# A change to a kernel

A Trainium2 kernel in Tile. Each change is traced through the code before it is run; then its result is given, and at the end why.

## The inputs

From the reference program:

~~~python
D_MODEL = 1024
BATCH = 1
SEQ = 512
DEPTH = 2
MEM_LEN = 256
HEAD_DIM = 64
N_SB_HEADS = 8
N_FOX_HEADS = 8
N_MEM_HEADS = 4
MEM_HEAD_DIM = 128
SB_W = N_SB_HEADS * HEAD_DIM
FOX_W = N_FOX_HEADS * HEAD_DIM
MEM_W = N_MEM_HEADS * MEM_HEAD_DIM
N_BRANCH = 3
IN_W = 3 * SB_W + 3 * FOX_W + N_FOX_HEADS + MEM_W
D_FF = ((8 * D_MODEL // 3 + 127) // 128) * 128
Q_BLOCK = 128
RMS_EPS = 1e-6
kernel_name = 'hybrid_sb_fox_mem_macaron'
_drawn_inputs = setup_inputs
def setup_inputs(seed: int = 0) -> dict:
    key = jax.random.key(seed)
    ks = jax.random.split(key, 32)
    L = DEPTH
    def w(k, shape, fan_in):
        return jax.random.normal(k, shape, jnp.float32) * (fan_in ** -0.5)
    def gain(k, shape):
        return 1.0 + 0.05 * jax.random.normal(k, shape, jnp.float32)
    return {
        'x': jax.random.normal(ks[0], (BATCH, SEQ, D_MODEL), jnp.float32),
        'mem': jax.random.normal(ks[1], (BATCH, MEM_LEN, D_MODEL), jnp.float32),
        'ffn1_pre_g': gain(ks[2], (L, D_MODEL)),
        'ffn1_post_g': gain(ks[3], (L, D_MODEL)),
        'ffn1_w_gate': w(ks[4], (L, D_MODEL, D_FF), D_MODEL),
        'ffn1_w_up': w(ks[5], (L, D_MODEL, D_FF), D_MODEL),
        'ffn1_w_down': w(ks[6], (L, D_FF, D_MODEL), D_FF),
        'mix_pre_g': gain(ks[7], (L, D_MODEL)),
        'mix_post_g': gain(ks[8], (L, D_MODEL)),
        'w_in': w(ks[9], (L, D_MODEL, IN_W), D_MODEL),
        'b_forget': 2.0 + 0.5 * jax.random.normal(ks[10], (L, N_FOX_HEADS), jnp.float32),
        'mem_norm_g': gain(ks[11], (D_MODEL,)),
        'w_mem_kv': w(ks[12], (L, D_MODEL, 2 * MEM_W), D_MODEL),
        'w_gate': w(ks[13], (L, D_MODEL, N_BRANCH * D_MODEL), D_MODEL),
        'b_gate': 0.02 * jax.random.normal(ks[14], (L, N_BRANCH * D_MODEL), jnp.float32),
        'w_br_sb': w(ks[15], (L, SB_W, D_MODEL), SB_W),
        'w_br_fox': w(ks[16], (L, FOX_W, D_MODEL), FOX_W),
        'w_br_mem': w(ks[17], (L, MEM_W, D_MODEL), MEM_W),
        'w_out': w(ks[18], (L, D_MODEL, D_MODEL), D_MODEL),
        'ffn2_pre_g': gain(ks[19], (L, D_MODEL)),
        'ffn2_post_g': gain(ks[20], (L, D_MODEL)),
        'ffn2_w_gate': w(ks[21], (L, D_MODEL, D_FF), D_MODEL),
        'ffn2_w_up': w(ks[22], (L, D_MODEL, D_FF), D_MODEL),
        'ffn2_w_down': w(ks[23], (L, D_FF, D_MODEL), D_FF),
    }
def setup_inputs(seed=0):
    import zlib
    import numpy as np
    out = dict(_drawn_inputs(seed))
    spreads = {}
    factors = {'mem_norm_g': 5.854, 'b_gate': 7.169}
    for name, (base, spread) in spreads.items():
        noise = np.random.default_rng([zlib.crc32(name.encode()), seed]).standard_normal(out[name].shape)
        drawn = base * np.exp(spread * noise) if base else spread * noise
        out[name] = __import__('jax').numpy.asarray(drawn.astype(out[name].dtype))
    for name, factor in factors.items():
        out[name] = (out[name] * factor).astype(out[name].dtype)
    return out
~~~

## The kernel

This version passes the check below. Parts that the changes do not touch are left out, as marked.

~~~python
import itertools
from contextlib import ExitStack, contextmanager
import concourse.bass as bass
import concourse.tile as tile
from concourse import mybir
from concourse.masks import make_identity
from concourse._compat import with_exitstack
F32 = mybir.dt.float32
F32R = mybir.dt.float32r
BF16 = mybir.dt.bfloat16
U16 = mybir.dt.uint16
AF = mybir.ActivationFunctionType
ALU = mybir.AluOpType
AX = mybir.AxisListType
PSUM = bass.MemoryType.PSUM
P = 128
EPS = 1e-6
@with_exitstack
def kernel_body(
    ctx: ExitStack,
    tc: tile.TileContext,
    x: bass.AP,
# ... lines 23 to 46 left out
):
    nc = tc.nc
    _, S, D = x.shape
    M = mem.shape[1]
    L = w_in.shape[0]
    NT = S // P
    ND = D // P
    MT = M // P
    HD = 64
    NP = 4
    NH = 8
    HEAD_ROWS = ((slice(0, HD), slice(HD, P), 0), (slice(HD, P), slice(0, HD), 1))
    NMH = 4
    NF = 22
    FC = 8
    NC = 2
    TRI = (0, 512, 896, 1152)
    TRIW = 1280
    QLO = (0, 128, 256, 256)
    cst = ctx.enter_context(tc.tile_pool(name="cst", bufs=1))
    sb = ctx.enter_context(tc.tile_pool(name="sb", bufs=1))
    ps = ctx.enter_context(tc.tile_pool(name="ps", bufs=1, space=PSUM))
    nc.scalar.preload_act_table_set("natural_log_exp_and_others")
    ident = cst.tile([P, P], F32, name="ident")
    make_identity(nc, ident)
    ident16 = cst.tile([P, P], BF16, name="ident16")
    eps_t = cst.tile([P, 1], F32, name="eps_t")
    nc.vector.memset(eps_t[:], D * EPS)
    one_t = cst.tile([P, 1], F32, name="one_t")
    nc.vector.memset(one_t[:], 1.0)
    causal16 = cst.tile([P, P], BF16, name="causal16")
    sel = cst.tile([104, NH], F32, name="sel")
    def tmp(name):
        return sb.tile([P, S], F32, tag="f32t", bufs=5, name=name)
    BUFS = {"u": 2, "v": 6, "q": 2, "k": 2, "o": 8, "tri": 2, "raw": 2, "rs": 1, "cs": 1, "wh": 4, "wl": 4, "f": 4}
    def stile(shape, tag, name, dt=F32R):
        return sb.tile(shape, dt, tag=tag, bufs=BUFS[tag], name=name)
    def blk(tag, name):
        return stile([P, 2, S], tag, name)
    def pbank(tag, name):
        return ps.tile([P, S], F32, tag=tag, bufs=4, name=name)
    gain_srcs = (ffn1_pre_g, ffn1_post_g, mix_pre_g, mix_post_g, ffn2_pre_g, ffn2_post_g)
    memg = cst.tile([P, ND], F32, name="memg")
    nbgate = cst.tile([P, L, 3 * ND], F32, name="nbgate")
    bgate = cst.tile([P, L, 3 * ND], F32, name="bgate")
    bfor = cst.tile([NH, L], F32, name="bfor")
    def vectors():
        vecs, n = tmp("vecs"), L * 3 * ND
        nc.gpsimd.dma_start(vecs[0:ND, 0:P], mem_norm_g.rearrange("(d p) -> d p", p=P))
        nc.gpsimd.dma_start(vecs[0:n, P:2 * P], b_gate.rearrange("l (d p) -> (l d) p", p=P))
        yield 0.0
        pt = pbank("z", "vecs_t")
        nc.tensor.transpose(pt[:, 0:ND], vecs[0:ND, 0:P], ident[0:ND, 0:ND])
        nc.tensor.transpose(pt[:, P:P + n], vecs[0:n, P:2 * P], ident[0:n, 0:n])
        nc.scalar.copy(memg[:], pt[:, 0:ND])
        nc.scalar.copy(bgate[:].rearrange("p l d -> p (l d)"), pt[:, P:P + n])
        nc.scalar.mul(nbgate[:].rearrange("p l d -> p (l d)"), pt[:, P:P + n], -1.0)
        yield 0.2
    def gain_row(i, l, tag, name):
        t = stile([P, D], tag, name, F32)
        nc.sync.dma_start(t[:], gain_srcs[i][l:l + 1, :].broadcast_to([P, D]))
        return t
# ... lines 109 to 124 left out
    def in_order(*engines):
# ... lines 126 to 131 left out
        for e in engines:
            prev = next((i for i in reversed(traced[:at]) if i.engine == e.engine), None)
            for i in traced[at:]:
                if i.engine == e.engine:
                    if prev is not None:
                        tc.add_manual_dep(i, prev.name, nosync, reason="in_order")
                    prev = i
    HALVES = (slice(0, S // 2), slice(S // 2, S))
    FULL = slice(0, S)
    def split(h_ap, l_ap, src, scale=None, later=False):
# ... lines 142 to 147 left out
        if later:
            return make
        both.append(make())
        if Q.pinned:
            for ins in both:
                tc.keep_in_program_order(ins)
    def sigmoid_neg(t, z, c):
        b, minus = nbgate[:, c[0], c[1]:c[1] + 1], bgate[:, c[0], c[1]:c[1] + 1]
        nc.scalar.activation(t, z, AF.Abs, bias=b)
        nc.scalar.activation(t, t, AF.Exp, scale=-1.0)
        nc.scalar.activation(t, t, AF.Ln, bias=one_t[:])
        nc.vector.scalar_tensor_tensor(t, z, minus, t, ALU.max, ALU.add)
        nc.scalar.activation(t, t, AF.Exp, scale=-1.0, bias=minus)
    def mm3(pt, lh, ll, rh, rl, start, stop, free=False):
        nc.tensor.matmul(pt, lh, rh, start=start, stop=False, skip_group_check=free)
        nc.tensor.matmul(pt, lh, rl, start=False, stop=False, skip_group_check=free)
        nc.tensor.matmul(pt, ll, rh, start=False, stop=stop, skip_group_check=free)
    def gemm(pt, units, m, act, ks=None):
        last = sum(un.nk for un in units) - 1
        for un in units:
            for k in range(un.nk):
                kk = un.k0 + k
                if ks is not None and kk not in ks:
                    continue
                c = slice(m * P, (m + 1) * P)
                ah, al = act(kk)
                mm3(pt, un.h[:, k, c], un.l[:, k, c], ah, al, kk == 0, kk == last)
                yield 3 * pt.shape[1] * PE_US
    def quad_act(ts):
        return lambda k, c=FULL: (ts[k // 4][:, k % 4, 0, c], ts[k // 4][:, k % 4, 1, c])
    def list_act(ts):
        return lambda k, c=FULL: (ts[k][:, 0, c], ts[k][:, 1, c])
    PE_US = 1 / 2370.0
    class Unit:
        def __init__(self, src, k0, nk, c0, ncol, name, scale=None):
            self.tags, self.place = ("wh", "wl"), "raw"
            self.src, self.k0, self.nk, self.c0, self.ncol, self.name, self.scale = src, k0, nk, c0, ncol, name, scale
            self.h = self.raw = None
        def waits(self):
            return self.raw is None and self.h is None
        def fetch(self):
            if not self.waits():
                return
            Q.took(self.place, 1)
            self.raw = stile([P, self.nk, self.ncol], self.place, "raw_" + self.name, F32)
            nc.sync.dma_start(self.raw[:], self.src[self.k0 * P:(self.k0 + self.nk) * P, self.c0:self.c0 + self.ncol]
                              .rearrange("(k p) c -> p k c", p=P))
        def load(self):
            if self.h is not None:
                return
            self.fetch()
            self.split_from(self.raw[:])
            self.loaded()
        def loaded(self):
            self.raw = None
            Q.took(self.place, -1)
            Q.fetch_ahead()
        def split_from(self, raw, **how):
            shape = [P, self.nk, self.ncol]
            if isinstance(self.tags, str):
                both = stile([P, 2] + shape[1:], self.tags, "w_" + self.name)
                self.h, self.l = both[:, 0], both[:, 1]
            else:
                self.h = stile(shape, self.tags[0], "wh_" + self.name)[:]
                self.l = stile(shape, self.tags[1], "wl_" + self.name)[:]
            return split(self.h, self.l, raw, scale=self.scale, **how)
    class BlockUnit(Unit):
        BLOCKS = ((0, 0), (1, 0), (0, 0), (1, 1), (1, 1), (0, 0), (1, 0))
        def __init__(self, n, src, rows, k0, nk, ncol, keep, name, place="raw"):
            super().__init__(src, k0, nk, 0, ncol, name)
            self.n, self.rows, self.keep, self.fetched, self.place = n, rows, keep, False, place
            self.heir, self.behind = None, False
        def inherits(self, un):
            un.heir, self.place = self, None
        def waits(self):
            return not self.fetched
        def block(self, dst, b):
            r = (b[0] * self.rows + self.k0) * P
            return nc.sync.dma_start(dst, self.src[r:r + self.nk * P, b[1] * self.ncol:(b[1] + 1) * self.ncol]
                                     .rearrange("(k p) c -> p k c", p=P))
        def fetch(self):
            if self.fetched:
                return
            self.fetched = True
            if self.n == 2:
                tc.keep_in_program_order(self.block(self.keep.get(self.k0), (0, 1)))
            if self.place is None:
                return
            Q.took(self.place, 1)
            self.raw = stile([P, self.nk, self.ncol], self.place, "raw_" + self.name, F32)
            self.block(self.raw[:], self.BLOCKS[self.n])
        def loaded(self):
            if self.heir is None:
                super().loaded()
            else:
                self.heir.raw, self.heir.place, self.raw = self.raw, self.place, None
# ... lines 244 to 258 left out
        def __init__(self, make):
            self.make, self.got = make, {}
        def get(self, *key):
            if key not in self.got:
                self.got[key] = self.make(*key)
            return self.got[key]
    def wpair(src, ktiles, c0, name, scale=None):
        return [Unit(src, k, min(4, ktiles - k), c0, 256, f"{name}_{k}", scale) for k in range(0, ktiles, 4)]
    RINGS = {"raw": BUFS["raw"], "o": 0, "v": 0}
    class Queue:
        AHEAD = 4
        def __init__(self):
            self.jobs, self.at, self.gen, self.hold = [], 0, None, False
            self.chains, self.t = [], 0.0
            self.fetched = {place: 0 for place in RINGS}
            self.pinned = False
            self.since = 0.0
        def add(self, units, run, ready=None):
            self.jobs.append((units, run, ready))
            return len(self.jobs)
        def step(self, limit):
# ... lines 280 to 297 left out
        def load_ahead(self, n=AHEAD):
            ahead, i = 0, self.at + 1
            while i < len(self.jobs) and ahead < n:
                for un in self.jobs[i][0]:
                    un.load()
                    ahead += 1
                i += 1
            self.hold = False
        def load_next(self, n):
            for units, _, _ in self.jobs[self.at + 1:]:
                for un in units:
                    if un.h is None:
                        if n == 0:
                            return
                        un.load()
                        n -= 1
        def fetch_ahead(self):
            for units, _, _ in self.jobs[self.at:]:
                for un in units:
                    if un.waits():
                        if un.place in RINGS and self.fetched[un.place] >= RINGS[un.place]:
                            return
                        un.fetch()
        def took(self, place, n):
            if place in RINGS:
                self.fetched[place] += n
        def until(self, n):
            while self.at < n and self.step(n) is not None:
                pass
        def past(self, n, us_, limit):
            self.until(n)
            while self.at == n and self.since < us_ and self.step(limit) is not None:
                pass
        def spawn(self, chain):
            self.chains.append([self.t, chain])
        def weave(self, chain, limit, must=0):
            self.chains, self.t = [], 0.0
# ... lines 335 to 353 left out
    Q = Queue()
    hT = []
    hsave = nc.dram_tensor("hsave", (NT, P, D), F32, kind="Internal").ap()
    gsave = [nc.dram_tensor(f"gsave{l}", (ND, P, S), F32, kind="Internal").ap() for l in range(L)]
    HF = (slice(0, S), slice(S, D))
    FULL_D = slice(0, D)
    def new_h(name):
        hT[:] = [stile([P, D], "o", f"h{name}_{t}", F32) for t in range(NT)]
    assert D == 32 * 32
    RS = -16.0
# ... lines 364 to 377 left out
    class Sub:
        def __init__(self, name, g_post, g_pre, half, tag, slack=0.0):
            self.slack = slack
            self.name, self.g_post, self.g_pre, self.half, self.tag = name, g_post, g_pre, half, tag
            self.done, self.us, self.held = set(), [], {}
        def ready(self, tiles):
            return lambda: self.done.issuperset(tiles)
        def begin(self):
            self.fs = [stile([P, D], "f", f"f{self.name}_{t}", F32) for t in range(NT)]
        def gains(self, quick=False):
# ... lines 388 to 401 left out
            self.sf, self.sh = ([sb.tile([P, 6], F32, tag="ns" + x, bufs=NT, name=f"n{x}{self.name}_{t}")
                                 for t in range(NT)] for x in "fh")
        def squared(self, src, st, a, junk):
            nc.scalar.activation(junk, src, AF.Square, accum_out=st[:, a:a + 1])
        def scaled(self, dst, src, hf):
            c = RS * (0.5 if self.half else 1.0)
            nc.vector.scalar_tensor_tensor(dst, src, c, self.gp[:, HF[hf]], ALU.mult, ALU.mult)
        def alloc(self):
            if not self.us:
                self.us = [stile([P, 4, 2, S], "u", f"us_{self.name}_{i}") for i in range(2)]
        def result(self, t, hf, src):
            sq = tmp(f"sq{self.name}_{t}_{hf}")
            self.squared(src, self.sf[t], hf, sq[:])
            scale = lambda: self.scaled(self.fs[t][:, HF[hf]], src, hf)
            if t in self.held:
                self.held[t] = scale
            else:
                self.held[t] = None
                scale()
        def residual(self, t):
            r = rstd(self.sf[t], 0, 1, self.held[t])
            f, h = self.fs[t], hT[t]
            if self.g_pre is None:
                for c in HF if t < NT - 1 else (HF[1], slice(0, S // 2), slice(S // 2, S)):
                    nc.vector.scalar_tensor_tensor(h[:, c], f[:, c], r, h[:, c], ALU.mult, ALU.add)
                    nc.sync.dma_start(out[0, t * P:(t + 1) * P, c], h[:, c])
            else:
                nc.vector.scalar_tensor_tensor(h[:], f[:], r, h[:], ALU.mult, ALU.add)
                self.squared(h[:], self.sh[t], 0, f[:])
        def normed(self, t, parts=(FULL_D,)):
            r = rstd(self.sh[t], 0)
            for c in parts:
                nc.vector.scalar_tensor_tensor(self.fs[t][:, c], hT[t][:, c], r, self.gq[:, c], ALU.mult, ALU.mult)
        def turned(self, t):
            self.alloc()
            ts_ = slice(t * P, (t + 1) * P)
            for hf in range(2):
                pt = pbank("z", f"ut{self.name}_{t}_{hf}")
                for e in range(4):
                    d = 4 * hf + e
                    nc.tensor.transpose(pt[:, e * P:(e + 1) * P], self.fs[t][:, d * P:(d + 1) * P], ident[:])
                split(self.us[hf][:, :, 0, ts_], self.us[hf][:, :, 1, ts_],
                      pt[:].rearrange("p (e q) -> p e q", e=4), scale=RS)
            self.done.add(t)
        def chain(self, t):
            self.residual(t)
            if self.g_pre is not None:
                yield ("wait", W_H)
                self.normed(t)
                yield ("wait", W_U[t] + self.slack)
                self.turned(t)
                yield ("pe", 0.9)
    W_H, W_U = 4.8, (8.0, 7.0, 6.5, 6.5)
    NG = 2
    ORDER = (0, 2, 1, 3, 4, 5, 6)
    SUM = (0, 1, 2, 0, 2, 0, 0)
    TO = ((0, 0), (0, 0), (1, 1), (0, 1), (0, 1), (1, 1), (1, 0))
    park = [nc.dram_tensor(f"park{i}", (NT, P, D), F32, kind="Internal").ap() for i in range(2 * L)]
    def ffn(l, src, wg, wu, wd, dst, name, spare, parked, plan, aside=None):
        hid, st = {}, {}
        hr, turns = {}, []
        f0 = NC * FC
        tags = ["q"] * 2 + ["o"] * 4
        act = lambda k, c=FULL: quad_act(src.us)(k, c)
        def hidden_rows(i):
            if i not in hr:
                hr[i] = stile([P, FC // 2, S], ("k", "tri")[i // 2], f"hr{name}_{i}", F32)
            return hr[i]
        def hidden(f, pg, pu):
            s = tmp(f"s{name}_{f}")
            nc.scalar.activation(s[:], pg[:], AF.Silu)
            if f < f0:
                nc.vector.tensor_tensor(hidden_rows(2 * f // FC)[:, f % (FC // 2)], pu[:], s[:], ALU.mult)
                return
            nc.vector.tensor_tensor(s[:], pu[:], s[:], ALU.mult)
            hid[f] = blk(tags[f - f0], f"hid{name}_{f}")
            split(hid[f][:, 0], hid[f][:, 1], s[:])
            if f == NF - 1:
                tc.keep_in_program_order(nc.scalar.preload_act_table_set("natural_log_exp_and_others"))
# ... lines 481 to 498 left out
                                nc.tensor.matmul(pt[:, c], wl, ah, start=False, stop=kk == ND - 1, skip_group_check=True)
                            else:
                                nc.tensor.matmul(pt[:, c], wh, ah, start=kk == 0 and half == 0, stop=False, skip_group_check=True)
                            yield (1 + low) * S // 2 * PE_US
            if half == 1:
                for m in range(2):
                    hidden(f + m, st["p"][m], st["p"][2 + m])
        def leave():
            if parked is not None:
                for t in range(NT):
                    nc.sync.dma_start(parked[t], hT[t][:])
            RINGS["o"] = 4
            Q.fetch_ahead()
        def back():
            RINGS["o"], RINGS["v"] = 0, 2
            new_h(f"f{name}")
            for t in range(NT):
                if parked is not None:
                    nc.sync.dma_start(hT[t][:], parked[t])
                else:
                    nc.sync.dma_start(hT[t][:], x[0, t * P:(t + 1) * P, :])
        def gates(f, ug, ms=range(2)):
            if ms[0] == 0:
                st[f] = [pbank("mm", f"pg{name}_{f + m}") for m in range(2)]
            for m in ms:
                yield from gemm(st[f][m][:], ug, m, act)
        def ups(f, uu, ms=range(2)):
            for m in ms:
                pu = pbank("mm", f"pu{name}_{f + m}")
                yield from gemm(pu[:], uu, m, act)
                hidden(f + m, st[f][m], pu)
        def block(i, j, part):
            return src.us[j][:, :, part, HALVES[i]]
        def sums():
            whole = lambda nm: stile([P, 4, S // 2], "f", nm + name, F32)[:]
            tt = nc.vector.tensor_tensor
            def fp32(i, j):
                t = whole(f"x{i}{j}")
                tt(t, block(i, j, 0).bitcast(F32), block(i, j, 1).bitcast(F32), ALU.add)
                return t
            def pair(n, t):
                h, l = (stile([P, 4, S // 2], "o" if n == 4 else "v", f"u{x}{name}_{n}")[:] for x in "hl")
                split(h, l, t)
                st["u", n] = h, l
            x21 = fp32(1, 0)
            yield
            s = fp32(1, 1)
            yield
            tt(s, x21, s, ALU.add)
            yield
            pair(2, s)
            x11 = fp32(0, 0)
            yield "S1"
            tt(s, s, x11, ALU.subtract)
            pair(3, s)
            yield "S2"
            tt(x11, x11, x21, ALU.subtract)
            tt(s, block(0, 1, 0).bitcast(F32), s, ALU.subtract)
            yield "S3"
            tt(s, s, block(0, 1, 1).bitcast(F32), ALU.add)
            pair(4, s)
            yield "S4"
            pair(5, x11)
        def beside(gen, steps, every):
            for i, us_ in enumerate(gen):
                if i % every == every - 1:
                    next(steps, None)
                yield us_
        def in_product(n):
            if n in (0, 1, 6):
                i, j = ((0, 0), (0, 1), None, None, None, None, (1, 1))[n]
                return [block(i, j, part) for part in range(2)]
            return st["u", n]
        def token_product(ci, up, n, uns):
            nm = f"{name}{'gu'[up]}_{ci}_{n}"
            if n in (0, 1, 2):
                st["c", ci, up, n] = [pbank("z" if n == 0 else "mm", f"pw{nm}_{e}") for e in range(2)]
            if n == 1:
                for e in range(2):
                    nc.scalar.copy(st["c", ci, up, 1][e][:], st["c", ci, up, 0][e][:])
            if n == 0:
                if not up:
                    st["s", ci] = {}
            pts = st["c", ci, up, SUM[n]]
            h, l = in_product(n)
            opens, ends = n in (0, 2), n in (1, 4, 6)
            for un in uns:
                for e in range(2):
                    c = slice(e * P, (e + 1) * P)
                    for k in range(un.nk):
                        kk = un.k0 + k
                        mm3(pts[e][:], h[:, kk, c], l[:, kk, c], un.h[:, k], un.l[:, k], opens and kk == 0,
                            ends and kk == ND // 2 - 1, free=True)
                        yield 3 * S * PE_US
                    turn(un.k0 + e)
            if n == 0:
                return
            q = TO[n]
            g = st["s", ci]
            if not up and q not in g:
                g[q] = stile([P, FC // 2, S // 2], "f", f"s{name}_{ci}_{q[0]}{q[1]}", F32)[:]
            g = g[q]
            r = hidden_rows(2 * ci + q[1])[:, :, HALVES[q[0]]] if up else g
            for e in range(2):
                p = pts[e][:].rearrange("p (f q) -> p f q", f=2)
                re, ge = r[:, 2 * e:2 * e + 2], g[:, 2 * e:2 * e + 2]
                if n in (2, 3):
                    nc.scalar.copy(re, p)
                elif n in (4, 5):
                    nc.vector.tensor_tensor(re, re, p, ALU.add)
                elif up:
                    nc.vector.tensor_tensor(ge, p, ge, ALU.mult)
                else:
                    nc.scalar.activation(re, p, AF.Silu)
            if n in (4, 5):
                if up:
                    nc.vector.tensor_tensor(g, r, g, ALU.mult)
                else:
                    nc.scalar.activation(r, r, AF.Silu)
            if up and n in (1, 4, 5, 6):
                turns.append([nm, g, (2 * ci + q[1], q[0]), n in (1, 5), 0, None, 2 if ci == 1 and n in (1, 6) else 3])
        def turn(kk):
            for one in turns:
                nm, g, (row, i), own, age, planes, back = one
                if kk == 1 and age == 0:
                    one[5] = planes = ([stile([P, 2, 2 * S], "rs", "tr" + nm, U16)[:, h] for h in range(2)] if own else
                                       [tmp(f"tr{nm}_{h}")[:].bitcast(U16) for h in range(2)])
                    words = g.rearrange("p f q -> p (f q)").bitcast(U16)
                    for h, plane in enumerate(planes):
                        part = tmp(f"th{nm}_{h}")[:].bitcast(U16)
                        nc.scalar.copy(part, words[:, h::2])
                        nc.sync.dma_start_transpose(plane.rearrange("p (r q) -> p r q", q=P), part)
                if kk in (0, 1) and age == back:
                    r = hidden_rows(row)[:].bitcast(U16)
                    nc.scalar.copy(r[:, :, i * S + kk:(i + 1) * S:2].rearrange("p f (e q) -> p e f q", e=2),
                                   planes[kk].rearrange("p (e f q) -> p e f q", e=2, q=P))
                if kk == ND // 2 - 1:
                    one[4] += 1
            turns[:] = [one for one in turns if one[4] <= one[6]]
        def token_products(ci, up):
            w, nm = (wu if up else wg)[l, :, ci * FC * P:(ci + 1) * FC * P], f"{'gu'[up]}{name}_{ci}"
            keep = Keep(lambda k0: stile([P, 2, S], "o", f"t{nm}_{k0}", F32)[:])
            places, had = itertools.cycle(("raw", "o", "o")), {}
            for n in ORDER:
                uns = [BlockUnit(n, w, ND // 2, k, 2, S, keep, f"{nm}_{n}_{k}", n in (2, 4) or next(places))
                       for k in range(0, ND // 2, 2)]
                if n in (2, 4):
                    for un, of in zip(uns, had[n - 2 + (n == 4)]):
                        un.inherits(of)
                had[n] = uns
                run = lambda n=n, uns=uns: token_product(ci, up, n, uns)
                early = ci == 0 and not up and n in ORDER[:4]
                yield uns, (lambda run=run: beside(run(), itertools.islice(st["some"], 1), 2)) if early else run
        def down_from(t, hf, pt):
            nc.scalar.copy(pt, dst.fs[t][:, HF[hf]])
        def first_factor(ci, n):
            a = lambda i, j: hr[2 * ci + j][:, :, HALVES[i]]
            nm = f"{name}_{ci}_{n}"
            h, l = (stile([P, FC // 2, S // 2], "v", f"a{x}{nm}")[:] for x in "hl")
            if n == 2:
                st["s", ci] = stile([P, FC // 2, S // 2], "v", f"as{nm}", F32)[:]
            s = st.get(("s", ci))
            if n == 2:
                nc.vector.tensor_tensor(s, a(1, 0), a(1, 1), ALU.add)
            elif n == 3:
                nc.vector.tensor_tensor(s, s, a(0, 0), ALU.subtract)
            elif n == 4:
                nc.vector.tensor_tensor(s, a(0, 1), s, ALU.subtract)
            elif n == 5:
                nc.vector.tensor_tensor(s, a(0, 0), a(1, 0), ALU.subtract)
            src = (a(0, 0), a(0, 1), s, s, s, s, a(1, 1))[n]
            split(h, l, src)
            st["a", ci, n] = h, l
        DOWN = [(ci, n) for ns in ((0,), (1,), (2,), (3, 4), (5,), (6,)) for ci in range(NC) for n in ns]
        def product(at, uns):
            ci, n = DOWN[at]
            first, last = ci == 0, ci == NC - 1
            if at == 0:
                RINGS["o"] = 2
                dst.begin()
            if at + 1 < len(DOWN):
                first_factor(*DOWN[at + 1])
            if first and n in (0, 2):
                st["b", SUM[n]] = [pbank("z", f"pd{name}_{n}_{e}") for e in range(2)]
            pts = st["b", SUM[n]]
            h, l = st.pop(("a", ci, n))
            opens, ends = first and n in (0, 2), last and n in (1, 4, 6)
            for un in uns:
                for e in range(2):
                    c = slice(e * P, (e + 1) * P)
                    for k in range(un.nk):
                        kk = un.k0 + k
                        mm3(pts[e][:], h[:, kk, c], l[:, kk, c], un.h[:, k], un.l[:, k], opens and kk == 0,
                            ends and kk == FC // 2 - 1, free=True)
                        yield 3 * S * PE_US
                    turn(un.k0 + e)
            if not last:
                return
            if n == 0:
                st["b", 1] = [pbank("z", f"pd{name}_1_{e}") for e in range(2)]
                for e in range(2):
                    nc.scalar.copy(st["b", 1][e][:], pts[e][:])
                return
            i, hf = TO[n]
            for e in range(2):
                f = dst.fs[2 * i + e][:, HF[hf]]
                if n in (4, 5):
                    nc.vector.tensor_tensor(f, f, pts[e][:], ALU.add)
                else:
                    nc.scalar.copy(f, pts[e][:])
        def products():
            keep = [Keep(lambda k0, ci=ci: stile([P, 2, S], "o", f"bt{name}_{ci}_{k0}", F32)[:]) for ci in range(NC)]
            had = {}
            for at, (ci, n) in enumerate(DOWN):
                w = wd[l, ci * FC * P:(ci + 1) * FC * P]
                uns = [BlockUnit(n, w, FC // 2, k, 2, S, keep[ci], f"d{name}_{ci}_{n}_{k}", ("raw", "o")[k // 2])
                       for k in range(0, FC // 2, 2)]
                for un in uns:
                    un.behind = n == 2
                if n == 4:
                    for un, of in zip(uns, had[ci, 3]):
                        un.inherits(of)
                had[ci, n] = uns
                yield uns, (lambda at=at, uns=uns: product(at, uns))
        marks, made = {}, {}
        def plain(f):
            ug = wpair(wg[l], ND, f * P, f"g{name}_{f}")
            uu = wpair(wu[l], ND, f * P, f"u{name}_{f}")
            return ug, uu
        def first_pair():
            ug, uu = plain(f0)
            some = st["some"] = sums()
            marks["early"] = ug + uu
            for un, place in zip(ug + uu, ("tri", "tri", (spare, spare), (spare, spare))):
                un.tags = place
            Q.add(ug + uu, lambda: halved(f0, ug, uu, 0), src.ready((0, 1)))
            Q.add([], lambda: beside(halved(f0, ug, uu, 1), itertools.islice(some, 4), 12), src.ready(range(NT)))
            marks["first"] = len(Q.jobs)
        def queue(what):
            kind, n = what[0], what[1]
            if kind in "gu":
# ... lines 740 to 766 left out
    def down(w, ktiles, act, name, dst, marks, before, begun=None, aside=None):
        PAIRS = ((0, 1), (2, 3))
# ... lines 769 to 785 left out
        def late(uns, hf, t):
            Q.hold = True
            ends = t == NT - 1 and not marks["next"][0]
            yield from tiles(uns, hf, (t,), (lambda: Q.load_next(1)) if ends else None)
            Q.spawn(dst.chain(t))
            if ends:
                Q.hold = False
# ... lines 793 to 796 left out
        def first():
            for un in uns[1] + marks["next"][0]:
                un.load()
            before()
            dst.gains()
            yield from tiles(uns[0], 0, PAIRS[0])
        def second():
            again = iter(uns[2])
            yield from tiles(uns[1], 1, PAIRS[1], lambda: next(again).load())
# ... lines 806 to 815 left out
    mem_rstd = cst.tile([P, MT, 2], F32, name="mem_rstd")
    def mem_stats():
        for t in range(MT):
            raw, ss = stile([P, D], "rs", f"mstat_{t}", F32), mem_rstd[:, t]
            nc.sync.dma_start(raw[:], mem[0, t * P:(t + 1) * P, :])
            yield 0.0
            nc.scalar.activation(raw[:], raw[:], AF.Square, accum_out=ss[:, 0:1])
            nc.vector.tensor_scalar(ss[:, 0:1], ss[:, 0:1], 1.0 / D, EPS, ALU.mult, ALU.add)
    def mem_norm(l, mn):
# ... lines 825 to 834 left out
        for t in range(MT):
            raw = stile([P, D], "v", f"mraw{l}_{t}", F32)
            nc.sync.dma_start(raw[:], mem[0, t * P:(t + 1) * P, :])
            nc.vector.tensor_scalar(raw[:], raw[:], mem_rstd[:, t, 1:2], None, ALU.mult)
            raws.append(raw)
        yield 0.0
        for i in range(ND // 2):
# ... lines 842 to 853 left out
    def mem_kv(l, mn, ks, vs):
        mact = lambda k: (mn[0][:, k], mn[1][:, k])
        def keys(c, un):
            kt = stile([P, 2, 2, M], "v", f"mk{l}_{c}")
            for m in range(2):
                pt = pbank("mm", f"pmk{l}_{c}_{m}")
                yield from gemm(pt[:, :M], un, m, mact)
                split(kt[:, 0, m], kt[:, 1, m], pt[:, :M])
            ks.append(kt)
        def values(un):
            pts = [pbank("mm", f"pmv{l}_{t}") for t in range(MT)]
# ... lines 865 to 895 left out
    def tri_tile(name):
        t = stile([P, 1 + 2 * TRIW // P, P], "tri", name)
        nc.gpsimd.memset(t[:, 0].bitcast(F32), 0.0)
        return t
    def tri_part(t, part, kt, lo=0):
        n = (1 + part) * TRIW // P if kt == NT - 1 else 1 + part * TRIW // P + TRI[kt] // P
        if lo:
            return t[:, 0:n + 1:n]
        return t[:, n:n + NT - kt]
# ... lines 905 to 917 left out
    def transposed(ptile, name):
        tri = tri_tile("pt" + name)
        for kt in reversed(range(NT)):
            pt = pbank("z", f"pt{name}_{kt}")
            for i in range(kt, NT):
                tc.keep_in_program_order(
                    nc.tensor.transpose(pt[:, i * P:(i + 1) * P], ptile[i][:, kt * P:(kt + 1) * P], ident[:]))
            split(tri_part(tri, 0, kt), tri_part(tri, 1, kt), pt[:, kt * P:].rearrange("p (a b) -> p a b", b=P))
        return tri
    CUT = NT * P + P
    def cuts(name):
        t = stile([P, CUT], "rs", "cut" + name, F32)
        nc.gpsimd.memset(t[:], 1.0)
        for c, before in ((CUT - 2 * P, 1), (CUT - P, 0)):
            o = t[:, c - before:c + P]
            nc.gpsimd.affine_select(out=o, in_=o, pattern=[[-1, P + before]], compare_op=ALU.not_equal, fill=0.0,
                                    base=before - 1, channel_multiplier=1)
        return t
# ... lines 936 to 968 left out
    def fox_pre(q, k, j, hd, cs, name):
        r, ro, _ = HEAD_ROWS[j]
        rs_ = slice(ro.start, min(ro.stop, 104))
        qk = stile([P, 2, S], "rs", "qk" + name)
        nc.gpsimd.tensor_copy(qk[r, 0], q[r, j])
        nc.gpsimd.tensor_copy(qk[r, 1], k[r, 2])
        nc.gpsimd.memset(qk[ro, 0].bitcast(F32), 1.0)
        nc.vector.tensor_scalar(qk[rs_, 1], cs[rs_].bitcast(F32), sel[rs_, hd:hd + 1], None, ALU.mult)
        return qk
    def fox_head(q, k, vts, pj, j, qk, ot, name, ahead):
# ... lines 979 to 984 left out
        for i in reversed(range(NT)):
# ... lines 986 to 991 left out
            st = sb.tile([P, 2], F32, tag="st", bufs=8, name=f"st{name}_{i}")
# ... lines 993 to 1006 left out
    def mem_head(q, ks, vs, hd, ot, name, begun):
        scale = P ** -0.5
        pts = []
        for i2 in range(NT // 2):
# ... lines 1011 to 1017 left out
            st = sb.tile([P, 4], F32, tag="st4", bufs=4, name=f"st{name}_{i2}")
# ... lines 1019 to 1026 left out
            for e in range(2):
                c = slice(e * M, (e + 1) * M)
                nc.vector.tensor_scalar(p[:, c], p[:, c], st[:, 2 + e:3 + e], None, ALU.mult)
            pts.append(p)
        yield ("pe", 1.3)
        yield ("wait", W_MM0)
# ... lines 1033 to 1055 left out
    W_K = 4.0
    FOX = (2, 3, 0, 1)
# ... lines 1058 to 1075 left out
    def mixing(l, src, ks, vs, rest, dst):
        act = lambda k, c=FULL: quad_act(src.us)(k, c)
        st, marks = {}, {}
        def q_mem(c, un):
            for m in range(2):
                i = 2 * c + m
                pt = pbank("mm", f"pqm{l}_{i}")
                yield from gemm(pt[:], un, m, act)
                qm = blk("qk"[m], f"qm{l}_{i}")
                split(qm[:, 0], qm[:, 1], pt[:])
                st.setdefault("qm", []).append(qm)
        def v_gates(br, c, un):
            st["fl"] = sb.tile([P, NT, NH], F32, tag="fl", bufs=1, name=f"fl{l}")
            for t in range(NT):
                if t % 2 == 0:
                    vt = stile([P, 4, 4, HD], "v", f"v{l}_{br}_{c}_{t // 2}")
                    st.setdefault(("v", br, c), []).append(vt)
                pt = pbank("mm", f"pv{l}_{br}_{c}_{t}")
                for un1 in un:
# ... lines 1095 to 1103 left out
        def v_half(br, c, un):
            for i in range(NT // 2):
                vt = stile([P, 4, 4, HD], "v", f"v{l}_{br}_{c}_{i}")
                st.setdefault(("v", br, c), []).append(vt)
                pt = yield from vproj(un, act, (2 * i, 2 * i + 1), f"pv{l}_{br}_{c}_{i}")
                split(vt[:, :, 0:4:3, :], vt[:, :, 1:3, :], pt[:].rearrange("p (a e c) -> p a e c", a=4, e=2))
        def proj(key, un, scale):
            nm = f"{key[0]}{l}_{key[1]}_{key[2]}"
            pt = pbank("mm", "p" + nm)
            yield from gemm(pt[:], [un], 0, act)
            if key[0] == "q":
                t = st[key] = blk("q", nm)
                for r, ro, j in HEAD_ROWS:
                    split(t[r, j], t[ro, j], pt[r], scale=scale)
            else:
                twice = key[1] == 0
                t = st[key] = stile([P, 4 if twice else 3, S], "k", nm)
                for r, ro, j in HEAD_ROWS:
                    split(t[r, j], t[r, 2 + j if twice else 2], pt[r])
# ... lines 1123 to 1126 left out
        def project_v(br, p):
            base = br * 1536 + 1024 + p // 2 * 2 * P
            if (br, p) == (1, FOX[0]):
                un = [Unit(w_in[l], k, min(3, ND - k), base, 2 * P + NH, f"v{l}_{br}_{p}_{k}")
                      for k in range(0, ND, 3)]
                Q.add(un, lambda: v_gates(br, p // 2, un))
            else:
                un = wpair(w_in[l], ND, base, f"v{l}_{br}_{p}")
                Q.add(un, lambda: v_half(br, p // 2, un))
        def project(br, p):
            base = br * 1536
            marks["before", br, p] = len(Q.jobs)
            for x, off, scale in (("q", 0, 0.125), ("k", 512, None)):
                un1 = Unit(w_in[l], 0, ND, base + off + p * P, P, f"{x}{l}_{br}_{p}")
                marks[br, p] = Q.add([un1], lambda x=x, un1=un1, scale=scale: proj((x, br, p), un1, scale))
                if (br, p, x) == (1, FOX[0], "k"):
                    Q.add([], lambda: forget_cumsum(l, st["fl"], st))
        def merge(br, w_br, dp, apart=False, saved=False):
# ... lines 1145 to 1147 left out
            def sigmoid(m):
                d = 2 * dp + m
                nm = f"{l}_{br}_{d}"
                pg = pbank("mm", "pg" + nm)
                yield from gemm(pg[:], ug, m, act)
                gate[m] = tmp("ga" + nm)
                sigmoid_neg(gate[m][:], pg[:], (l, br * ND + d))
                if saved:
                    nc.sync.dma_start(gsave[l][d], gate.pop(m)[:])
            def run():
# ... lines 1158 to 1164 left out
                for m in range(2):
                    d = 2 * dp + m
                    nm = f"{l}_{br}_{d}"
                    if not apart:
                        yield from sigmoid(m)
                    a = gate[m]
                    pb = pbank("mm", "pb" + nm)
                    yield from gemm(pb[:], ub, m, list_act(st["o", br]))
                    md = st["merged"][d // 2][:, d % 2]
# ... lines 1174 to 1178 left out
                    if br == 1:
                        mt = blk("v" if d < 4 else "qk"[d % 2], f"ms{l}_{d}")
                        split(mt[:, 0], mt[:, 1], md)
                        st["ms"].append(mt)
            if not apart:
                return Q.add(ug + ub, run)
# ... lines 1185 to 1197 left out
        for i, (br, _) in enumerate(heads):
# ... lines 1199 to 1206 left out
            if i in (1, 3):
                fox.append(merge(1, w_br_fox, i // 2, True, True))
        for dp in range(2, ND // 2):
            fox.append(merge(1, w_br_fox, dp, True, True))
        for then in fox:
            then()
        limits = [marks["before", *h] for h in heads[2:]] + 3 * [marks["gates", 1]]
        limits = [[min(n, marks["gates", 0]) if i < NP else n for n in limits[i:i + 2]] for i in range(len(heads))]
        def reload():
            dst.begin()
            new_h(f"m{l}")
            for i in range(NT):
                nc.sync.dma_start(hT[i][:], hsave[i])
# ... lines 1220 to 1226 left out
                def head(i):
                    Q.until(marks["qm", i // 2])
                    return mem_head(st["qm"][i], ks, vs, i, st["o", 2][i], f"m{l}_{i}",
                                    lambda: Q.until(marks["values"]))
                def part(g):
                    for kind, us_ in g:
                        yield (kind, us_)
                        if kind == "wait":
                            return
# ... lines 1236 to 1241 left out
                    for kind, us_ in gen:
                        if kind == "wait" and i + 1 == NMH:
                            Q.past(marks[0, 0], W_K, marks[0, 1])
                            begun[0, 0] = stick(0, 0)
                            yield next(begun[0, 0])
                        yield kind, us_
                    gen = following
            def stick(p, j):
                return stick_head(st["q", 0, p], st["k", 0, p], st["v", 0, p // 2], p % 2, j, st["cut"], st["o", 0][p],
                                  f"s{l}_{p}_{j}")
            def pre(at, j):
                if j == 2:
                    at, j = at + 1, 0
                p = FOX[at] if at < NP else None
                if (p, j) not in fx and ("k", 1, p) in st:
                    fx[p, j] = fox_pre(st["q", 1, p], st["k", 1, p], j, 2 * p + j, st["cs"], f"{l}_{p}_{j}")
            def fox(at, j):
                pre(at, j)
                p = FOX[at]
                return fox_head(st["q", 1, p], st["k", 1, p], st["v", 1, p // 2], p % 2, j, fx[p, j], st["o", 1][p],
                                f"f{l}_{p}_{j}", lambda: pre(at, j + 1))
            begun, fx = {}, {}
            st["cut"] = cuts(f"{l}")
            st["o", 0] = [blk("o", f"o{l}_0_{p}") for p in range(NP)]
            Q.weave(mems(), marks[0, 1])
            for p in range(NP):
                Q.past(marks[0, p], W_K, limits[p][0])
                for j in range(2):
                    Q.weave(begun.pop((p, j), None) or stick(p, j), limits[p][j])
            st["o", 1] = [blk("o", f"o{l}_1_{p}") for p in range(NP)]
            for at, p in enumerate(FOX):
                Q.past(marks[1, p], W_K, limits[NP + at][0])
                for j in range(2):
                    Q.weave(fox(at, j), limits[NP + at][j])
            Q.until(limits[-1][-1])
        marks["run"] = run
        return marks
    LAYERS = range(L)
    kvs = [([], []) for _ in LAYERS]
    subs = [Sub("x", None, (0, 0), False, "k")]
    for l in LAYERS:
        subs.append(Sub(f"a{l}", (1, l), (2, l), True, "k", 4.0))
        subs.append(Sub(f"b{l}", (3, l), (4, l), False, "v"))
        subs.append(Sub(f"c{l}", (5, l), (0, l + 1) if l < L - 1 else None, True, "k"))
    def warm(n):
        for _ in range(n):
            tc.keep_in_program_order(nc.tensor.matmul(wps[:], wsb[:, 0:P], wsb[:, 0:S], start=True, stop=True))
    def begin():
        sub = subs[0]
        new_h("x")
        Q.hold = True
        nc.sync.dma_start(hT[0][:], x[0, 0:P, :])
        warm(6)
        sub.gains(quick=True)
        nc.sync.dma_start(hT[1][:], x[0, P:2 * P, :])
        ug = Q.jobs[0][0]
        for un in ug[2:]:
            un.place = "v"
        for un in ug[:2]:
            un.fetch()
        nc.sync.dma_start(hT[2][:], x[0, 2 * P:3 * P, :])
        for un in ug[2:]:
            un.fetch()
        nc.sync.dma_start(hT[3][:], x[0, 3 * P:4 * P, :])
        sub.begin()
        sub.alloc()
        lows = {}
        def turn(t, hf):
            ts_ = slice(t * P, (t + 1) * P)
            pt = pbank("z", f"utx_{t}_{hf}")
            for e in range(4):
                d = 4 * hf + e
                nc.tensor.transpose(pt[:, e * P:(e + 1) * P], sub.fs[t][:, d * P:(d + 1) * P], ident[:])
            lows[t, hf] = split(sub.us[hf][:, :, 0, ts_], sub.us[hf][:, :, 1, ts_],
                                pt[:].rearrange("p (e q) -> p e q", e=4), scale=RS, later=True)
        def stats(t):
            sub.squared(hT[t][:], sub.sh[t], 0, sub.fs[t][:])
            return rstd(sub.sh[t], 0)
        def scaled(t, hf, r):
            nc.vector.scalar_tensor_tensor(sub.fs[t][:, HF[hf]], hT[t][:, HF[hf]], r, sub.spread[hf][:], ALU.mult, ALU.mult)
        with in_order(nc.scalar, nc.vector):
            r = stats(0)
            for hf in range(2):
                scaled(0, hf, r)
            r = stats(1)
            for hf in range(2):
                turn(0, hf)
            warm(3)
            low0 = ug[0].split_from(ug[0].raw[:], later=True)
            for hf in range(2):
                scaled(1, hf, r)
            turn(1, 0)
            turn(1, 1)
            low1 = ug[1].split_from(ug[1].raw[:], later=True)
            lows[0, 0]()
            lows[1, 0]()
            low0()
            ug[0].loaded()
            lows[0, 1]()
            lows[1, 1]()
            low1()
            ug[1].loaded()
            r = stats(2)
            for hf in range(2):
                scaled(2, hf, r)
            for un in ug[2:]:
                un.load()
            for pt, c in zip(sub.spread, HF):
                nc.scalar.copy(sub.gq[:, c], pt[:])
            sub.squared(hT[3][:], sub.sh[3], 0, sub.fs[3][:])
            sub.normed(3)
        sub.done.update((0, 1))
        for t, us_ in ((2, 6.5), (3, 3.2)):
            yield ("wait", us_)
            sub.turned(t)
            yield ("pe", 0.9)
    PLAN = 6 * [("G", 0)] + [("U", 0), ("G", 0), ("m", 0)] + 5 * [("U", 0)] + [("G", 1), ("U", 0)] + 5 * [("G", 1)]
    PLAN += [("U", 1), ("G", 1)] + 5 * [("U", 1)] + [("a", 0), ("d", 0), ("U", 1), ("d", 0)]
    downs = iter(12 * [("d", 0)])
    slots = iter([(kind, f, m) for f in (18, 20) for kind in "gu" for m in range(2)])
    for n in (0, 2, 1, 1, 2, 2, 1, 1):
        PLAN += list(itertools.islice(downs, n)) + [next(slots)]
    PLAN += list(downs)
    def boundary(before, must, limit):
        Q.until(before["late"])
        Q.weave(None, limit, must)
    wps, wsb = pbank("z", "warm"), tmp("warm").bitcast(BF16)
    nc.vector.memset(wsb[:, 0:S], 0.0)
    mc = None
    for l in LAYERS:
        i, mn = 3 * l, []
        ma = ffn(l, subs[i], ffn1_w_gate, ffn1_w_up, ffn1_w_down, subs[i + 1], f"a{l}", "v",
                 park[2 * l] if l else None, PLAN, lambda l=l, mn=mn: mem_norm(l, mn))
        rest = mem_kv(l, mn, *kvs[l])
        mb = mixing(l, subs[i + 1], *kvs[l], rest, subs[i + 2])
        if l == 0:
            Q.weave(begin(), ma["first"])
            more_constants()
        else:
            for part, units in zip(mc["next"], (ma["early"][:2], ma["early"][2:])):
                part.extend(units)
            for un in ma["early"][2:]:
                un.place = "v"
            boundary(mc, mc["end"], ma["first"])
        boundary(ma, ma["end"], mb["first"])
        mb["run"]()
        mc = ffn(l, subs[i + 2], ffn2_w_gate, ffn2_w_up, ffn2_w_down, subs[i + 3], f"c{l}", "o", park[2 * l + 1], PLAN)
        for part, units in zip(mb["next"], (mc["early"][:2], mc["early"][2:])):
                part.extend(units)
        boundary(mb, mb["end"], mc["first"])
    boundary(mc, mc["end"], mc["end"])
_INS = ['x', 'mem', 'ffn1_pre_g', 'ffn1_post_g', 'ffn1_w_gate', 'ffn1_w_up', 'ffn1_w_down',
        'mix_pre_g', 'mix_post_g', 'w_in', 'b_forget', 'mem_norm_g', 'w_mem_kv', 'w_gate', 'b_gate',
        'w_br_sb', 'w_br_fox', 'w_br_mem', 'w_out',
        'ffn2_pre_g', 'ffn2_post_g', 'ffn2_w_gate', 'ffn2_w_up', 'ffn2_w_down']
def kernel(**inputs):
    import numpy as _np
    import concourse.bacc as _bacc
    from concourse.bass_utils import run_bass_kernel_spmd as _run
    nc = _bacc.Bacc("TRN2", target_bir_lowering=False, num_devices=1)
    arrays, args = {}, []
    for name in _INS:
        a = _np.ascontiguousarray(inputs[name])
        arrays[f"in_{name}_dram"] = a
        args.append(nc.dram_tensor(f"in_{name}_dram", a.shape, mybir.dt.from_np(a.dtype), kind="ExternalInput").ap())
    args.append(nc.dram_tensor("out_0_dram", (1, 512, 1024), F32, kind="ExternalOutput").ap())
    with tile.TileContext(nc) as tc:
        kernel_body(tc, *args)
    r = _run(nc, [arrays], core_ids=[0])
    return r.results[0]["out_0_dram"]
~~~

## The check

Each version is built for the chip and then run in the instruction-level simulator with its race detector on. The run must end, and the outputs must be finite and agree with the reference within bounds. A version can fail by a data race, a semaphore race, a deadlock, NaN or inf, wrong values, a read of memory that it has not written, or a refusal by the build. The simulator fills memory that was never written with NaN and refuses most reads of bytes that still belong to an earlier tile. Tile gives a tile its slot at its first write; tiles of one tag take their slots in the order in which the code first writes them, while other ready work may be reordered; a deadlock over slots is found when the kernel is built. The race detector takes semaphore waits and drains, with what follows from them, as order. Queue order serves between TensorE's matmuls and transposes, except in the row-tile case below; on another engine it does not order a compute instruction's write after an earlier compute instruction's read, whatever the distance. It also counts as data races, when nothing orders them, two engines on one PSUM bank and 32-partition quadrant, reads included; two matmuls from different row tiles of one tiling mode into one bank and quadrant; and two Pool instructions in which different Q7 cores both read or both write the same 16 partitions, the cores being counted from each operand's start partition. A wait on an engine's compute instruction covers its earlier compute instructions. Most reads of SBUF or PSUM bytes last written under another tensor's name are refused, padding included.

## Change 1, to the kernel above

~~~diff
--- before.py
+++ after.py
@@ -616,7 +616,7 @@
                 else:
                     nc.scalar.activation(r, r, AF.Silu)
             if up and n in (1, 4, 5, 6):
-                turns.append([nm, g, (2 * ci + q[1], q[0]), n in (1, 5), 0, None, 2 if ci == 1 and n in (1, 6) else 3])
+                turns.append([nm, g, (2 * ci + q[1], q[0]), n in (1, 5), 0, None, 2 if ci == 1 and n == 1 else 3])
         def turn(kk):
             for one in turns:
                 nm, g, (row, i), own, age, planes, back = one
~~~

### Trace

1. The diff has one hunk. In `token_product`, the last field of each `turns` entry (`back`) changes for `ci == 1 and n == 6` from 2 to 3. The entry with n = 1 keeps 2 and all others keep 3. The field decides when `turn` copies the two transposed planes into `hidden_rows(row)`, and when the entry is dropped. Touched: `hr[2]` (tag "tri") and two plane tiles of tag "f32t".

2. What the entry holds. For n = 6, `TO[6]` is (1, 0), so q = (1, 0) and the entry's third field is (2·1+0, 1): row 2, half 1. `own` is false, so the planes are `tmp` tiles. The product result goes to `ge` (`tensor_tensor(ge, p, ge, ALU.mult)`), not to `r`.

3. How age runs. The loop over `uns` has k0 = 0, 2 and e = 0, 1, so `turn` sees kk = 0, 1, 2, 3 once per product. At kk = 1 with age 0 the planes are made and the transposing DMAs issued. At kk = 3 age rises by one. The copies back run at kk = 0 and kk = 1 of the product whose age equals `back`. The drop test `one[4] <= one[6]` keeps the entry until then, so the copy is not lost.

4. Which products follow the last U? `PLAN` for chunk 1 has `("U", 1), ("G", 1)`, then `5 * [("U", 1)]`, then `("a", 0), ("d", 0), ("U", 1), ("d", 0)`. ORDER is 0, 2, 1, 3, 4, 5, 6, so the seventh U is n = 6. It stands after the first "d". The body of `queue` is partly left out; the counts agree with the printed generators, with 7 per G or U and 1+1+12 = 14 "d", which is `len(DOWN)`.

5. Ages for n = 6, appended at the end of that U: product at = 1 has age 0 (planes made), at = 2 age 1, at = 3 age 2, at = 4 age 3. The old value copies back during at = 3; the new one during at = 4.

6. Who reads row 2, half 1? DOWN is (0,0), (1,0), (0,1), (1,1), (0,2), (1,2), (0,3), (0,4), and so on. `product` calls `first_factor(*DOWN[at + 1])` before its matmul loop. At at = 4 that is `first_factor(1, 2)`, whose first instruction is `tensor_tensor(s, a(1, 0), a(1, 1), ALU.add)`. `a(1, 0)` with ci = 1 is `hr[2][:, :, 256:512]`, exactly the region the n = 6 entry fills.

7. So at at = 4 the read is traced first and the copies back follow at kk = 0 and 1. Tile sees a read followed by a write and orders them that way; it cannot move the write ahead of the read.

8. Does something else write that half earlier? Direct writes to `r` in the up pass happen for n = 2, 3, 4, 5: TO gives (1,1), (0,1), (0,1), (1,1), all on row 3 for ci = 1. The n = 1 entry fills (0, 0): row 2, half 0. `hidden(f, ...)` writes `hidden_rows` only for f < 16, while the printed plain pairs begin at f0 = 16. Nothing else fills row 2, half 1.

9. What lies in those bytes? `hr[2]` is `stile([P, 4, 512], "tri")`, 8192 bytes per partition. Half 1 of its first f row is bytes 1024 to 2047. `first_pair` gave `("tri", "tri")` to early weights of [P, 4, 256], 4096 bytes each; with two "tri" slots, both were used by that tag. `hr[2]` takes one of them, so these bytes still belong to an earlier tile. In the first FFN the higher f rows reach bytes above 4096, perhaps never written. Either way the read is of bytes `hr[2]` has not written.

10. Are the other entries still in time? n = 1: age 0 at n = 3, copied back at n = 5, before at = 0 calls `first_factor(1, 0)`. n = 4: ages 0 to 3 over n = 5, at = 0, n = 6, at = 1; `first_factor(1, 1)` is called at at = 2. n = 5: age 3 at at = 2, before at = 4. Only n = 6 is late.

11. Slots: two "f32t" planes live one product longer, out of five buffers. Between at = 3 and at = 4 the printed code of `product` asks for no other `tmp` beyond those of `turn`. No cycle over slots shows here.

12. Weighing. The fault is certain on every schedule, since `first_factor(1, 2)` precedes the only writes of its operand by one product's start. It is met in layer 0's first FFN, at a VectorE read of half 1 of `hr[2]`. A refusal of bytes not written under that tile's name comes before any wrong values or NaN in an output.

Verdict before the run: it reads memory that it has not written, or goes out of bounds (chance of passing: 3 in 100).

### Result

The version read memory that it had not written, or went out of bounds.

~~~text
RuntimeError: Attempt to read data for sbuf tensor hra0_2_1533 (id: 245) accessed memory that's potentially conflicting with
  - w_ga0_16_4_177 (line 83, id: 41)
~~~

## Trying a fix

Steps 5 to 9 found this. `hra0_2` in the message is `hr[2]` of the FFN named `a0`, and `w_ga0_16_4` is the early gate weight of pair 16 with k0 = 4, one of the two given tag "tri". A repair must put both plane copies of the n = 6 entry ahead of `first_factor(1, 2)` while `back` stays 3.

~~~diff
--- before.py
+++ after.py
@@ -677,5 +677,6 @@
                 RINGS["o"] = 2
                 dst.begin()
-            if at + 1 < len(DOWN):
+            late = DOWN[at + 1:at + 2] == [(NC - 1, 2)]
+            if at + 1 < len(DOWN) and not late:
                 first_factor(*DOWN[at + 1])
             if first and n in (0, 2):
@@ -693,4 +694,6 @@
                         yield 3 * S * PE_US
                     turn(un.k0 + e)
+                    if late and un.k0 + e == 1:
+                        first_factor(*DOWN[at + 1])
             if not last:
                 return
~~~

At `at` = 4 the copies at kk = 0 and 1 are now traced before `first_factor(1, 2)` reads row 2, half 1, and its pair is still made before product 5 pops it. The six "v" slots hold the two triples of n = 2 as before, and the remaining matmuls of product 4 need none of the delayed tiles. The two "f32t" planes end before the next printed hidden slot. The left-out queue code is the main risk. Chance of passing: 88 in 100.

The patched version passed the check.

The run confirms that the copies now precede the read, in every FFN the check ran; the patched version was not run on a chip. The patch cures the fault and keeps `back` at 3. At `at` = 4 the factor for product 5 is now traced after kk = 1, with half of product 4's matmuls still to come. That the queue code is harmless was a guess at left-out lines.

## Why change 1 failed

The deciding rule is the check's: most reads of bytes that still belong to an earlier tile are refused, this VectorE read among them. Tile keeps the traced order of a read and a later write to the same region, so it cannot supply data that the code writes afterwards. Before the change, age 2 put both copies in the product before `first_factor(1, 2)`. On a chip (not run) the sum would be made from stale weights, giving finite wrong values.

The trace in hindsight. The forecast before the first run was right by the right cause. Steps 5 to 7 decided it, and they hold.

Step 9 is false in "[P, 4, 256], 4096 bytes each": with a string tag, `split_from` makes [P, 2, 4, 256], which is 8192 bytes. Its "bytes above 4096, perhaps never written" therefore fails too, since the earlier tile spans all 8192 bytes of `hr[2]`.

Step 4's counts hold: seven U, seven G and fourteen "d". Steps 4 and 5 rest on the partly left-out `queue` and `Queue.step`; the refusal, and the pass of the patched version, agree with them.

To carry over. When a deferred write is moved by one turn, list the step at which it lands and the step whose prologue first reads that region, and check whether the read stands before the write within the same step.
